# The GpSimd block-move DMAs that carry the squared gate-up tiles into the transposed layout, in both FFN halves

A Trainium2 kernel in raw Bass, reviewed for correctness before it was run.

## The reference

~~~python
import jax, jax.numpy as jnp
from jax import lax
import numpy as np
D_MODEL = 2048
BATCH = 1
SEQ = 256
DEPTH = 1
D_FF = 5632
CONV_WIDTH = 1024
CONV_K = 3
N_HEADS = 16
N_KV = 4
GROUP = N_HEADS // N_KV
HEAD_DIM = 64
ATTN_WIDTH = N_HEADS * HEAD_DIM
MIX_WIDTH = CONV_WIDTH + ATTN_WIDTH
KV_WIDTH = N_KV * HEAD_DIM
CMP_BLOCK = 32
CMP_STRIDE = 16
CMP_HIDDEN = 256
SLC_BLOCK = 64
SLC_TOPK = 16
N_LOCAL = 2
WINDOW = 512
Q_BLOCK = 128
N_GATES = 3
ROPE_THETA = 10000.0
EPS = 1e-6
NEG = -1e30
FORCE = 1e9
IN_WIDTH = 3 * CONV_WIDTH + ATTN_WIDTH + 6 * KV_WIDTH + N_GATES * N_HEADS
kernel_name = "hybrid_conv_nsa_macaron"
def rmsnorm(x, g):
    xf = x.astype(jnp.float32)
    y = xf * lax.rsqrt(jnp.mean(xf * xf, axis=-1, keepdims=True) + EPS)
    return (y * g.astype(jnp.float32)).astype(x.dtype)
def swiglu(h, wg, wu, wd):
    return (jax.nn.silu(h @ wg) * (h @ wu)) @ wd
def rope_tables(s):
    pos = jnp.arange(s, dtype=jnp.float32)
    inv = ROPE_THETA ** (-jnp.arange(0, HEAD_DIM, 2, dtype=jnp.float32) / HEAD_DIM)
    ang = pos[:, None] * inv[None, :]
    return jnp.cos(ang), jnp.sin(ang)
def apply_rope(x, cos, sin):
    x1, x2 = jnp.split(x, 2, axis=-1)
    c = cos[None, :, None, :]
    s = sin[None, :, None, :]
    return jnp.concatenate([x1 * c - x2 * s, x2 * c + x1 * s], axis=-1).astype(x.dtype)
def masked_softmax(s, mask):
    s = jnp.where(mask, s.astype(jnp.float32), NEG)
    return jax.nn.softmax(s, axis=-1) * mask
def short_conv_mixer(h, b_gate, c_gate, conv_w):
    u = c_gate * h
    y = lax.conv_general_dilated(
        u, conv_w[:, None, :].astype(u.dtype), window_strides=(1,),
        padding=[(CONV_K - 1, 0)], dimension_numbers=("NWC", "WIO", "NWC"),
        feature_group_count=CONV_WIDTH)
    return b_gate * y
def compress(tok, w1, w2, pe):
    s = tok.shape[1]
    n_cmp = (s - CMP_BLOCK) // CMP_STRIDE + 1
    idx = jnp.arange(n_cmp)[:, None] * CMP_STRIDE + jnp.arange(CMP_BLOCK)[None, :]
    blocks = tok[:, idx] + pe[None, None, :, None, :]
    hid = jax.nn.gelu(jnp.einsum('bnlhd,ldf->bnhf', blocks, w1))
    return jnp.einsum('bnhf,fd->bnhd', hid, w2)
def nsa_attention(q, kc, vc, ks, vs, kw, vw, gates):
    bsz, s = q.shape[0], q.shape[1]
    n_cmp = kc.shape[1]
    n_slc = s // SLC_BLOCK
    top_k = min(SLC_TOPK, n_slc)
    n_qb = s // Q_BLOCK
    q = (q * (HEAD_DIM ** -0.5)).reshape(bsz, s, N_KV, GROUP, HEAD_DIM)
    gates = gates.reshape(bsz, s, N_KV, GROUP, N_GATES)
    cmp_start = jnp.arange(n_cmp) * CMP_STRIDE
    cmp_end = cmp_start + CMP_BLOCK - 1
    slc_start = jnp.arange(n_slc) * SLC_BLOCK
    overlap = jnp.clip(jnp.minimum(cmp_start[:, None] + CMP_BLOCK, slc_start[None, :] + SLC_BLOCK)
                       - jnp.maximum(cmp_start[:, None], slc_start[None, :]), 0, None)
    overlap = overlap.astype(jnp.float32) / CMP_BLOCK
    ks_blk = ks.reshape(bsz, n_slc, SLC_BLOCK, N_KV, HEAD_DIM).transpose(0, 3, 1, 2, 4)
    vs_blk = vs.reshape(bsz, n_slc, SLC_BLOCK, N_KV, HEAD_DIM).transpose(0, 3, 1, 2, 4)
    kw_pad = jnp.pad(kw, ((0, 0), (WINDOW, 0), (0, 0), (0, 0)))
    vw_pad = jnp.pad(vw, ((0, 0), (WINDOW, 0), (0, 0), (0, 0)))
    bi = jnp.arange(bsz)[:, None, None, None]
    hi = jnp.arange(N_KV)[None, None, :, None]
    jblk = jnp.arange(n_slc)
    def block(c):
        s0 = c * Q_BLOCK
        qc = lax.dynamic_slice_in_dim(q, s0, Q_BLOCK, axis=1)
        gc = lax.dynamic_slice_in_dim(gates, s0, Q_BLOCK, axis=1)
        t = s0 + jnp.arange(Q_BLOCK)
        sc = jnp.einsum('bqhgd,bnhd->bqhgn', qc, kc)
        mc = (cmp_end[None, :] <= t[:, None])[None, :, None, None, :]
        pc = masked_softmax(sc, mc)
        o_cmp = jnp.einsum('bqhgn,bnhd->bqhgd', pc.astype(vc.dtype), vc)
        imp = jnp.einsum('bqhgn,nj->bqhj', pc, overlap)
        tb = t // SLC_BLOCK
        forced = (jblk[None, :] == 0) | ((jblk[None, :] <= tb[:, None])
                                         & (jblk[None, :] > tb[:, None] - N_LOCAL))
        valid = slc_start[None, :] <= t[:, None]
        imp = jnp.where(forced[None, :, None, :], FORCE, imp)
        imp = jnp.where(valid[None, :, None, :], imp, NEG)
        top_val, top_idx = lax.top_k(imp, top_k)
        sel_ok = top_val > 0.5 * NEG
        k_sel = ks_blk[bi, hi, top_idx]
        v_sel = vs_blk[bi, hi, top_idx]
        k_sel = k_sel.reshape(bsz, Q_BLOCK, N_KV, top_k * SLC_BLOCK, HEAD_DIM)
        v_sel = v_sel.reshape(bsz, Q_BLOCK, N_KV, top_k * SLC_BLOCK, HEAD_DIM)
        pos = top_idx[..., None] * SLC_BLOCK + jnp.arange(SLC_BLOCK)
        ms = sel_ok[..., None] & (pos <= t[None, :, None, None, None])
        ms = ms.reshape(bsz, Q_BLOCK, N_KV, 1, top_k * SLC_BLOCK)
        ss = jnp.einsum('bqhgd,bqhmd->bqhgm', qc, k_sel)
        ps = masked_softmax(ss, ms)
        o_slc = jnp.einsum('bqhgm,bqhmd->bqhgd', ps.astype(v_sel.dtype), v_sel)
        kwc = lax.dynamic_slice_in_dim(kw_pad, s0, Q_BLOCK + WINDOW, axis=1)
        vwc = lax.dynamic_slice_in_dim(vw_pad, s0, Q_BLOCK + WINDOW, axis=1)
        p = s0 - WINDOW + jnp.arange(Q_BLOCK + WINDOW)
        dist = t[:, None] - p[None, :]
        mw = ((dist >= 0) & (dist < WINDOW) & (p >= 0)[None, :])[None, :, None, None, :]
        sw = jnp.einsum('bqhgd,bkhd->bqhgk', qc, kwc)
        pw = masked_softmax(sw, mw)
        o_win = jnp.einsum('bqhgk,bkhd->bqhgd', pw.astype(vwc.dtype), vwc)
        o = gc[..., 0:1] * o_cmp + gc[..., 1:2] * o_slc + gc[..., 2:3] * o_win
        return o.reshape(bsz, Q_BLOCK, ATTN_WIDTH)
    out = lax.map(block, jnp.arange(n_qb))
    return out.transpose(1, 0, 2, 3).reshape(bsz, s, ATTN_WIDTH)
def hybrid_mixer(h, w_in, conv_w, cmp_k_w1, cmp_k_w2, cmp_k_pe, cmp_v_w1, cmp_v_w2,
                 cmp_v_pe, conv_out_norm, attn_out_norm, w_out, cos, sin):
    bsz, s, _ = h.shape
    proj = h @ w_in
    sizes = [CONV_WIDTH, CONV_WIDTH, CONV_WIDTH, ATTN_WIDTH] + [KV_WIDTH] * 6
    cuts = list(np.cumsum(sizes))
    (c_h, c_b, c_c, q, k_c, v_c, k_s, v_s, k_w, v_w, g) = jnp.split(proj, cuts, axis=-1)
    y_conv = short_conv_mixer(c_h, c_b, c_c, conv_w)
    hd = lambda a, n: a.reshape(bsz, s, n, HEAD_DIM)
    q = apply_rope(hd(q, N_HEADS), cos, sin)
    k_c = apply_rope(hd(k_c, N_KV), cos, sin)
    k_s = apply_rope(hd(k_s, N_KV), cos, sin)
    k_w = apply_rope(hd(k_w, N_KV), cos, sin)
    kc = compress(k_c, cmp_k_w1, cmp_k_w2, cmp_k_pe)
    vc = compress(hd(v_c, N_KV), cmp_v_w1, cmp_v_w2, cmp_v_pe)
    gates = jax.nn.sigmoid(g).reshape(bsz, s, N_HEADS, N_GATES)
    y_attn = nsa_attention(q, kc, vc, k_s, hd(v_s, N_KV), k_w, hd(v_w, N_KV), gates)
    y = jnp.concatenate([rmsnorm(y_conv, conv_out_norm), rmsnorm(y_attn, attn_out_norm)], axis=-1)
    return y @ w_out
def setup_inputs(seed: int = 0) -> dict:
    key = jax.random.key(seed)
    ks = jax.random.split(key, 24)
    f32 = jnp.float32
    nrm = lambda k, shape, scale: (jax.random.normal(k, shape, f32) * scale)
    gain = lambda k, n: 1.0 + 0.02 * jax.random.normal(k, (DEPTH, n), f32)
    L = DEPTH
    return {
        "x": jax.random.normal(ks[0], (BATCH, SEQ, D_MODEL), f32),
        "ffn1_norm": gain(ks[1], D_MODEL),
        "ffn1_wg": nrm(ks[2], (L, D_MODEL, D_FF), D_MODEL ** -0.5),
        "ffn1_wu": nrm(ks[3], (L, D_MODEL, D_FF), D_MODEL ** -0.5),
        "ffn1_wd": nrm(ks[4], (L, D_FF, D_MODEL), D_FF ** -0.5),
        "mix_norm": gain(ks[5], D_MODEL),
        "w_in": nrm(ks[6], (L, D_MODEL, IN_WIDTH), D_MODEL ** -0.5),
        "conv_w": nrm(ks[7], (L, CONV_K, CONV_WIDTH), CONV_K ** -0.5),
        "cmp_k_w1": nrm(ks[8], (L, CMP_BLOCK, HEAD_DIM, CMP_HIDDEN), (CMP_BLOCK * HEAD_DIM) ** -0.5),
        "cmp_k_w2": nrm(ks[9], (L, CMP_HIDDEN, HEAD_DIM), CMP_HIDDEN ** -0.5),
        "cmp_k_pe": nrm(ks[10], (L, CMP_BLOCK, HEAD_DIM), 0.1),
        "cmp_v_w1": nrm(ks[11], (L, CMP_BLOCK, HEAD_DIM, CMP_HIDDEN), (CMP_BLOCK * HEAD_DIM) ** -0.5),
        "cmp_v_w2": nrm(ks[12], (L, CMP_HIDDEN, HEAD_DIM), CMP_HIDDEN ** -0.5),
        "cmp_v_pe": nrm(ks[13], (L, CMP_BLOCK, HEAD_DIM), 0.1),
        "conv_out_norm": gain(ks[14], CONV_WIDTH),
        "attn_out_norm": gain(ks[15], ATTN_WIDTH),
        "w_out": nrm(ks[16], (L, MIX_WIDTH, D_MODEL), MIX_WIDTH ** -0.5),
        "ffn2_norm": gain(ks[17], D_MODEL),
        "ffn2_wg": nrm(ks[18], (L, D_MODEL, D_FF), D_MODEL ** -0.5),
        "ffn2_wu": nrm(ks[19], (L, D_MODEL, D_FF), D_MODEL ** -0.5),
        "ffn2_wd": nrm(ks[20], (L, D_FF, D_MODEL), D_FF ** -0.5),
        "final_norm": 1.0 + 0.02 * jax.random.normal(ks[21], (D_MODEL,), f32),
    }
def reference(x, ffn1_norm, ffn1_wg, ffn1_wu, ffn1_wd, mix_norm, w_in, conv_w,
              cmp_k_w1, cmp_k_w2, cmp_k_pe, cmp_v_w1, cmp_v_w2, cmp_v_pe,
              conv_out_norm, attn_out_norm, w_out, ffn2_norm, ffn2_wg, ffn2_wu,
              ffn2_wd, final_norm):
    cos, sin = rope_tables(x.shape[1])
    for i in range(DEPTH):
        x = x + 0.5 * swiglu(rmsnorm(x, ffn1_norm[i]), ffn1_wg[i], ffn1_wu[i], ffn1_wd[i])
        x = x + hybrid_mixer(rmsnorm(x, mix_norm[i]), w_in[i], conv_w[i],
                             cmp_k_w1[i], cmp_k_w2[i], cmp_k_pe[i],
                             cmp_v_w1[i], cmp_v_w2[i], cmp_v_pe[i],
                             conv_out_norm[i], attn_out_norm[i], w_out[i], cos, sin)
        x = x + 0.5 * swiglu(rmsnorm(x, ffn2_norm[i]), ffn2_wg[i], ffn2_wu[i], ffn2_wd[i])
    return rmsnorm(x, final_norm)
_drawn_inputs = setup_inputs
def setup_inputs(seed=0):
    import zlib
    import numpy as np
    out = dict(_drawn_inputs(seed))
    spreads = {}
    factors = {'ffn1_norm': 5.03,
     'cmp_k_pe': 5.458,
     'conv_out_norm': 5.827,
     'attn_out_norm': 5.85,
     'ffn2_norm': 8.0,
     'final_norm': 2.747}
    for name, (base, spread) in spreads.items():
        noise = np.random.default_rng([zlib.crc32(name.encode()), seed]).standard_normal(out[name].shape)
        drawn = base * np.exp(spread * noise) if base else spread * noise
        out[name] = __import__('jax').numpy.asarray(drawn.astype(out[name].dtype))
    for name, factor in factors.items():
        out[name] = (out[name] * factor).astype(out[name].dtype)
    return out
~~~

## The kernel before

This version passed the check below.

Parts that the change does not touch are left out, as marked.

~~~python
import concourse.bass as bass
from concourse import mybir
from contextlib import ExitStack
F32 = mybir.dt.float32
F32R = mybir.dt.float32r
BF16 = mybir.dt.bfloat16
ALU = mybir.AluOpType
ACT = mybir.ActivationFunctionType
AX = mybir.AxisListType
P = 128
TOK = 256
NT = TOK // P
DM = 2048
FF = 5632
CH = 512
KD = DM // P
KF = FF // P
NFC = FF // CH
NDC = DM // CH
GK = 2
SLOTS = 4
CONV = 1024
CT = CONV // P
HEADS, KV, GRP, HD = 16, 4, 4, 64
CMP_BLOCK, CMP_STRIDE, CMP_HID = 32, 16, 256
NCMP = (TOK - CMP_BLOCK) // CMP_STRIDE + 1
NCP = 16
SQ = 32
QB = P // SQ
EPS = 1e-6
BIG = 1e30
JD = KD // GK
JF = KF // GK
JH = CT // GK
FFN_GROUPS = 2 * NFC * JD + NDC * JF
MIX0 = FFN_GROUPS
N_IN = 11
IN_COL = [4096, 3072, 3584, 4608, 5120, 2560, 512, 2048, 0, 1536, 1024]
KC, Q0, Q1, KS, KW, CC_UP, CH_UP, CC_LO, CH_LO, CB_UP, CB_LO = range(N_IN)
GU_AT = 3
# ... lines 41 to 52 left out
MIX_ORDER = mixer_order()
AT = {key: MIX0 + n for n, key in enumerate(MIX_ORDER)}
FFN0 = [0, MIX0 + len(MIX_ORDER)]
END = FFN0[1] + FFN_GROUPS
OUT0 = AT[("out", 1), 0]
WARM = [9, 11]
TICK0 = AT[("in", CH_UP), 4]
UNITS = NT * KV
PARK_AT = [AT[("in", Q0), 0] + 2 * n for n in range(2 * NDC)]
BACK_AT = [OUT0 - 1 + n for n in range(2 * NDC)]
# ... lines 63 to 68 left out
GATE_COL = 5632
NG = 3 * HEADS
CONV_K_ORDER = [2, 3, 0, 1]
V_FFN1, V_MIX, V_FFN2, V_CONVW, V_GC, V_GA, V_PEK, V_PEV, NVEC = 0, 16, 32, 48, 72, 80, 88, 104, 120
C_ID, C_CAUSAL, C_CMASK, C_BMASK, C_VALID, C_COS, C_SIN, C_ONE = 0, 128, 256, 288, 292, 294, 422, 550
NCONST = 551
RS_FFN1, RS_MIX, RS_CONV, RS_ATT, RS_FFN2, RS_FINAL = range(6)
TICKS = GRP * (UNITS - 1) + 10
# ... lines 77 to 114 left out
def build_program(nc, a, out):
    USE, EXTRA, seen = mixer_banks()
    X_USE = {4: (0, NDC, seen[4]), 5: (0, NDC, seen[5])}
# ... lines 118 to 129 left out
    x_parked = nc.dram_tensor("x_parked", (NT, P, DM), F32, kind="Internal").ap().rearrange("t p d -> p t d")
# ... lines 131 to 168 left out
    gu = sb("gu", [P, NT, CH])
    gu_sq = sb("gu_sq", [P, NT, CH])
    gu_raw = sb("gu_raw", [P, NT, QB, CH // QB])
    at[0] = zone
# ... lines 173 to 239 left out
    def cv(c):
        return p_h[:, c % 2, c // 2 * TOK:c // 2 * TOK + TOK]
    def cv_pair(n):
        return p_h[:, :, n * TOK:n * TOK + TOK]
    ctx = ExitStack()
    with ctx:
        ps = ctx.enter_context(nc.psum_tensor("ps", [P, 8, CH], F32))
        sem = lambda n: ctx.enter_context(nc.semaphore(n))
        landed = [sem(f"landed{s}") for s in range(SLOTS)]
        hi_ready = sem("hi_ready")
        lo_ready = sem("lo_ready")
        group_done = sem("group_done")
        x_half_landed = sem("x_half_landed")
        x_landed = [sem(f"x_landed{n}") for n in range(NDC)]
        warm_ready = sem("warm_ready")
        warm_done = sem("warm_done")
        ident_landed = sem("ident_landed")
        gains_landed = sem("gains_landed")
        consts_landed = sem("consts_landed")
        small_landed = sem("small_landed")
        gate_w_landed = sem("gate_w_landed")
        g_fin_landed = sem("g_fin_landed")
        masks_ready = sem("masks_ready")
        vecs_full = sem("vecs_full")
        vecs_ready = sem("vecs_ready")
        full = {b: sem(f"bank_full{b}") for b in (4, 5, 6, 7)}
        free = {b: sem(f"bank_free{b}") for b in (4, 5, 6, 7)}
        operand_hi = sem("operand_hi")
        ssq_done = sem("ssq_done")
        var_done = sem("var_done")
        root_done = sem("root_done")
        rs_done = sem("rs_done")
        silu_done = sem("silu_done")
        gu_done = sem("gu_done")
        gu_squares = sem("gu_squares")
        gu_moving = sem("gu_moving")
        gu_moved = sem("gu_moved")
        gu_hi = sem("gu_hi")
        gu_lo = sem("gu_lo")
        resid_done = sem("resid_done")
        proj_done = sem("proj_done")
        q_roped = sem("q_roped")
        kvd_ready = sem("kvd_ready")
        ks_roped = sem("ks_roped")
        pads_zero = sem("pads_zero")
        blk_ready = sem("blk_ready")
        blk_hi_ready = sem("blk_hi_ready")
        blk_lo_ready = sem("blk_lo_ready")
        gates_scaled = sem("gates_scaled")
        gate_w_hi = sem("gate_w_hi")
        gate_w_lo = sem("gate_w_lo")
        gates_exp = sem("gates_exp")
        mins_ready = sem("mins_ready")
        x_stored = sem("x_stored")
        x_back = [sem(f"x_back{n}") for n in range(NDC)]
        qT_ready = sem("qT_ready")
        q_hi_ready = sem("q_hi_ready")
        q_lo_ready = sem("q_lo_ready")
        k_hi_ready = sem("k_hi_ready")
        v_hi_ready = sem("v_hi_ready")
        v_lo_ready = sem("v_lo_ready")
        gates_ready = sem("gates_ready")
        rsum_ready = sem("rsum_ready")
        p_scaled = sem("p_scaled")
        pT_hi_ready = sem("pT_hi_ready")
        half_shifted = sem("half_shifted")
        pc_scaled = sem("pc_scaled")
        att_sq_ready = sem("att_sq_ready")
        att_sq_sum = sem("att_sq_sum")
        aT_hi_ready = sem("aT_hi_ready")
        aT_lo_ready = sem("aT_lo_ready")
        u_ready = sem("u_ready")
        tap0_ready = sem("tap0_ready")
        conv_ready = sem("conv_ready")
        ysq_ready = sem("ysq_ready")
        ysum_ready = sem("ysum_ready")
        pool_step = sem("pool_step")
        ycT_hi_ready = sem("ycT_hi_ready")
        ycT_lo_ready = sem("ycT_lo_ready")
        gelu_in = sem("gelu_in")
        gelu_exp = sem("gelu_exp")
        hid_ready = sem("hid_ready")
        cdiff_ready = sem("cdiff_ready")
        cexp_ready = sem("cexp_ready")
        y_att_ready = sem("y_att_ready")
        first_tile_done = sem("first_tile_done")
        final_ssq = [sem(f"final_ssq{t}") for t in range(NT)]
        final_var = [sem(f"final_var{t}") for t in range(NT)]
        final_root = [sem(f"final_root{t}") for t in range(NT)]
        final_rs = [sem(f"final_rs{t}") for t in range(NT)]
        xg_ready = sem("xg_ready")
        final_act = sem("final_act")
        final_dve = sem("final_dve")
        stored = sem("stored")
        act_step = sem("act_step")
        dve_step = sem("dve_step")
        def landed_value(c, i=None, per=0):
            extra = sum(AT[("cmp",), j] <= c and AT[("cmp",), j] % SLOTS == c % SLOTS for j in range(JD))
            return count(16 * (c // SLOTS + 1 + extra), i, 16 * per // SLOTS)
        block = ctx.enter_context(nc.Block())
        @block.sync
        def _(sp):
            def load(c, src, i=None, per=0, halves=None):
                if c >= SLOTS:
                    sp.wait_ge(lo_ready, count(c - SLOTS + 1, i, per))
                s = c % SLOTS
                if halves is None:
                    sp.dma_start(raw[:, s, :, :], src).then_inc(landed[s], 16)
                else:
                    sp.dma_start(raw[:, s, :, 0:CMP_HID], halves[0]).then_inc(landed[s], 16)
                    sp.dma_start(raw[:, s, :, CMP_HID:CH], halves[1]).then_inc(landed[s], 16)
            def load_x(n):
                lo = n * CH
                if n == 0:
                    lo = CH // 2
                    sp.dma_start(x[:, :, 0:lo], x_in[:, :, 0:lo]).then_inc(x_half_landed, 16)
                sp.dma_start(x[:, :, lo:n * CH + CH], x_in[:, :, lo:n * CH + CH]).then_inc(x_landed[n], 16)
            def ffn(f):
                c = FFN0[f]
                for j in range(JD):
                    if f == 0 and j % 2 == 0:
                        load_x(j // 2)
                    load(c + j, wg[f][:, GK * j:GK * j + GK, 0:CH])
                c += JD
                for j in range(JD):
                    load(c + j, wu[f][:, GK * j:GK * j + GK, 0:CH])
                c += JD
                with sp.Fori(0, NFC - 1) as i:
                    for j in range(JD):
                        load(c + j, wg[f][:, GK * j:GK * j + GK, bass.ds(i * CH + CH, CH)], i, 2 * JD)
                    for j in range(JD):
                        load(c + JD + j, wu[f][:, GK * j:GK * j + GK, bass.ds(i * CH + CH, CH)], i, 2 * JD)
                c += 2 * JD * (NFC - 1)
                for n in range(NDC):
                    if f == 1 and n == 1:
                        sp.wait_ge(group_done, c)
                        sp.dma_start(g_fin[:, :], a["final_norm"].partition_broadcast(P)).then_inc(g_fin_landed, 16)
                    for j in range(JF):
                        load(c + JF * n + j, wd[f][:, GK * j:GK * j + GK, n * CH:n * CH + CH])
            ffn(0)
            for (job, j), c in AT.items():
                if c in PARK_AT:
                    n, t = divmod(PARK_AT.index(c), NT)
                    cols = slice(n * CH, n * CH + CH)
                    sp.wait_ge(resid_done, 2 * (n + 1))
                    sp.dma_start(x_parked[:, t, cols], x[:, t, cols]).then_inc(x_stored, 16)
                if c in BACK_AT:
                    n, t = divmod(BACK_AT.index(c), NT)
                    cols = slice(n * CH, n * CH + CH)
                    bank, u = USE["QK", NT * HEADS - 1]
                    sp.wait_ge(full[bank], u + 1)
                    sp.dma_start(x[:, t, cols], x_parked[:, t, cols]).then_inc(x_back[n], 16)
                k = slice(GK * j, GK * j + GK)
                if job[0] == "in":
                    load(c, w_in[:, k, IN_COL[job[1]]:IN_COL[job[1]] + CH])
                elif job[0] == "cmp":
                    load(c, None, halves=(w1[0][:, k, :], w1[1][:, k, :]))
                else:
                    half, n = divmod(job[1], NDC)
                    k = GK * (JH + j if half else CONV_K_ORDER[j])
                    load(c, w_out[:, k:k + GK, n * CH:(n + 1) * CH])
            ffn(1)
            for t in range(NT):
                for h in range(2):
                    for q in range(2):
                        sp.wait_ge((final_dve, final_act)[h], 2 * t + q + 1)
                        cols = slice((2 * h + q) * CH, (2 * h + q + 1) * CH)
                        sp.dma_start(y_out[:, t, cols], y_fin[:, t, cols]).then_inc(stored, 16)
            sp.wait_ge(stored, 16 * 4 * NT)
        @block.gpsimd
        def _(pool):
            small = [(V_MIX, KD, a["mix_norm"].rearrange("l (k p) -> (l k) p", p=P)),
                     (V_FFN2, KD, a["ffn2_norm"].rearrange("l (k p) -> (l k) p", p=P)),
                     (V_CONVW, 3 * CT, a["conv_w"].rearrange("l w (k p) -> (l w k) p", p=P)),
                     (V_GC, CT, a["conv_out_norm"].rearrange("l (k p) -> (l k) p", p=P)),
                     (V_GA, CT, a["attn_out_norm"].rearrange("l (k p) -> (l k) p", p=P)),
                     (V_PEK, KD, a["cmp_k_pe"].rearrange("l (k w) d -> (l k) (w d)", w=2)),
                     (V_PEV, KD, a["cmp_v_pe"].rearrange("l (k w) d -> (l k) (w d)", w=2))]
            pool.wait_ge(hi_ready, JD - 2)
            pool.dma_start(consts[:, P:NCONST], a["shape_consts"][:, P:NCONST]).then_inc(consts_landed, 16)
            for row, n, src in small:
                pool.dma_start(vec_rows[row:row + n, :], src).then_inc(small_landed, 16)
            for half in range(2):
                pool.dma_start(w2k[:, :, half, :], w2[0]).then_inc(small_landed, 16)
            pool.dma_start(w2v[:, :, :], w2[1]).then_inc(small_landed, 16)
            pool.wait_ge(ident_landed, 16)
            pool.wait_ge(consts_landed, 16)
            pool.tensor_copy(ident_b[:, :], ident)
            for br in range(2):
                pool.tensor_copy(causal_b[:, br, :], consts[:, C_CAUSAL:C_CAUSAL + P])
            cm = consts[:, C_CMASK:C_CMASK + NT * NCP].rearrange("p (t n) -> p t n", t=NT)
            for t in range(NT):
                ins = pool.tensor_copy(cmask_b[:, t, :, :], cm[:, t, :].unsqueeze(1).to_broadcast([P, HEADS, NCP]))
            ins.then_inc(masks_ready, 1)
            def gu_blocks(f, n, i=None):
                pool.wait_ge(gu_squares, count(NFC * f + n + 1, i, 1))
                pool.sem_inc(gu_moving, 1)
                for a_ in range(QB):
                    for c_ in range(QB):
                        pool.dma_start(gu_raw[c_ * SQ:c_ * SQ + SQ, :, a_, :],
                                       gu_sq[a_ * SQ:a_ * SQ + SQ, :, c_ * P:c_ * P + P]).then_inc(gu_moved, 16)
            def ffn(f):
                with pool.Fori(0, NFC - 1) as i:
                    gu_blocks(f, 0, i)
                gu_blocks(f, NFC - 1)
            ffn(0)
            pool.wait_ge(group_done, MIX0)
            pool.memset(blk_f, 0.0).then_inc(pads_zero, 1)
            def weigh(m):
                t, h = divmod(m, HEADS)
                u, r = divmod(m, GRP)
                nk = (t + 1) * P
                if m == 0:
                    pool.wait_ge(gates_ready, 1)
                pool.wait_ge(rsum_ready, m + 1)
                for br in range(2):
                    p = prob[:, u % 2, r, br * nk:br * nk + nk]
                    ins = pool.tensor_scalar(p, p, sums[:, m, br:br + 1], gate[:, t, h, 1 + br:2 + br], ALU.mult,
                                             ALU.mult)
                ins.then_inc(p_scaled, 1)
            for m in range(NT * HEADS):
                weigh(m)
            ysq = lambda c: uT[:, c:c + 2, 0:TOK]
            pool.wait_ge(ysq_ready, 2)
            pool.tensor_tensor(ysq(4), ysq(4), ysq(6), ALU.add).then_inc(pool_step, 1)
            pool.wait_ge(ysq_ready, 4)
            pool.tensor_tensor(ysq(0), ysq(0), ysq(2), ALU.add).then_inc(pool_step, 1)
            pool.wait_ge(pool_step, 2)
            pool.tensor_tensor(ysq(0), ysq(0), ysq(4), ALU.add).then_inc(ysum_ready, 1)
            pool.wait_ge(att_sq_ready, 2)
            pool.tensor_tensor(att_sq[:, 0:4, :], att_sq[:, 0:4, :], att_sq[:, 4:8, :], ALU.add).then_inc(pool_step, 1)
            pool.wait_ge(pool_step, 3)
            pool.tensor_tensor(att_sq[:, 0:2, :], att_sq[:, 0:2, :], att_sq[:, 2:4, :], ALU.add).then_inc(att_sq_sum, 1)
            ffn(1)
        @block.tensor
        def _(pe):
            mm = nc.tensor.matmul
            def group(c, i, per, hi, lo, k, banks, first, last, tiles=range(NT), signal=group_done):
                pe.wait_ge(lo_ready, count(c + 1, i, per))
                s = c % SLOTS
                for kk in range(GK):
                    for t, bank in enumerate(banks):
                        if t not in tiles:
                            continue
                        o = ps[:, bank, :]
                        x_hi = hi[:, k + kk, t * P:t * P + P]
                        x_lo = lo[:, k + kk, t * P:t * P + P]
                        mm(o, x_hi, w_hi[:, s, kk, :], start=first and kk == 0, stop=False)
                        mm(o, x_hi, w_lo[:, s, kk, :], start=False, stop=False)
                        ins = mm(o, x_lo, w_hi[:, s, kk, :], start=False, stop=last and kk == GK - 1)
                if signal is not None:
                    ins.then_inc(signal, 1)
            def compressed_group(c, j):
                pe.wait_ge(lo_ready, c + 1)
                s = c % SLOTS
                for kk in range(GK):
                    for v in range(2):
                        o = ps[:, 4 + v, 0:CMP_HID]
                        b = blk_st[:, GK * j + kk, v, :, :].rearrange("p s n -> p (s n)")
                        cols = slice(v * CMP_HID, (v + 1) * CMP_HID)
                        mm(o, b, w_hi[:, s, kk, cols], start=j == 0 and kk == 0, stop=False)
                        ins = mm(o, b, w_lo[:, s, kk, cols], start=False, stop=j == JD - 1 and kk == GK - 1)
                ins.then_inc(group_done, 1)
            def job(c, n, hi, lo, pair, i=None, per=0, after={}, before={}, ends=True):
                for j in range(n):
                    for f in before.get(j, ()):
                        f()
                    group(c + j, i, per, hi, lo, GK * j, [2 * pair, 2 * pair + 1], j == 0, ends and j == n - 1)
                    for f in after.get(j, ()):
                        f()
            def to_bank(bank, n, i=None, per=0):
                if n:
                    pe.wait_ge(free[bank], count(n, i, per))
            def transposes(bank, pieces):
                for o, src in pieces:
                    ins = pe.transpose(ps[:, bank, o:o + P], src, ident)
                ins.then_inc(full[bank], 1)
            def x_transposes(which, n):
                if which == 0:
                    pe.wait_ge(x_half_landed if n == 0 else x_landed[n], 16)
                else:
                    pe.wait_ge(resid_done, 2 * (NDC * (1 if which == 1 else 3) - NDC + n + 1))
                for b in range(2):
                    if which == n == 0 and b == 1:
                        pe.wait_ge(gains_landed, 16)
                        pe.transpose(ps[:, 6, 0:KD], vec_rows[0:KD, :], consts[0:KD, 0:KD]).then_inc(vecs_full, 1)
                        pe.wait_ge(x_landed[0], 16)
                    to_bank(4 + b, operand_use(which, b, n))
                    transposes(4 + b, [(kk * TOK + t * P, x[:, t, (4 * n + 2 * b + kk) * P:][:, 0:P])
                                       for kk in range(2) for t in range(NT)])
            def x_operand(which, j):
                pe.wait_ge(free[4 + j % 2], operand_use(which, j % 2, j // 2) + 1)
            def vector_transposes():
                pe.wait_ge(small_landed, 16 * 10)
                pe.transpose(ps[:, 7, 0:NVEC], vec_rows[0:NVEC, :], consts[0:NVEC, 0:NVEC]).then_inc(vecs_full, 1)
            def warm_up(n):
                for _ in range(WARM[n]):
                    ins = mm(ps[:, 7, :], junk[:, 0:P], junk[:, 0:CH], start=True, stop=True)
                ins.then_inc(warm_done, 1)
                pe.wait_ge(warm_done, n + 1)
            def ffn(f):
                which = 0 if f == 0 else 2
                c = FFN0[f]
                before = {j: [lambda j=j: x_operand(which, j)] for j in range(JD)}
                if f == 0:
                    x_transposes(0, 0)
                    warm_up(1)
                    after = {2 * n - 2: [lambda n=n: x_transposes(0, n)] for n in range(1, NDC)}
                else:
                    after = {3: [lambda: x_transposes(2, NDC - 1)]}
                job(c, JD, hT_hi, hT_lo, 0, after=after, before=before)
                c += JD
                job(c, JD, hT_hi, hT_lo, 1)
                c += JD
                with pe.Fori(0, NFC - 1) as i:
                    pe.wait_ge(silu_done, count(2 * (NFC * f + 1), i, 2))
                    job(c, JD, hT_hi, hT_lo, 0, i, 2 * JD)
                    pe.wait_ge(gu_done, count(2 * (NFC * f + 1), i, 2))
                    job(c + JD, JD, hT_hi, hT_lo, 1, i, 2 * JD)
                c += 2 * JD * (NFC - 1)
                pe.wait_ge(silu_done, 2 * NFC * (f + 1))
                for n in range(NDC):
                    if n == 0:
                        before = {0: [lambda: pe.wait_ge(gu_lo, NFC * f + NFC - 1)],
                                  JF - 2: [lambda: pe.wait_ge(gu_lo, NFC * f + NFC)]}
                        after = {}
                        if f == 0:
                            after[6] = [vector_transposes]
                    else:
                        before = {}
                        if n == 1:
                            pe.wait_ge(gu_done, 2 * NFC * (f + 1))
                        if f == 0:
                            after = {3: [lambda: x_transposes(1, n - 1)]}
                        else:
                            after = {3: [lambda: pe.wait_ge(resid_done, 2 * (3 * NDC + n))]}
                    last = f == 1 and n == NDC - 1
                    job(c + JF * n, JF - SLOTS * last, guT_hi, guT_lo, n % 2, before=before, after=after,
                        ends=not last)
                    if last:
                        for t in range(NT):
                            for j in range(JF - SLOTS, JF):
                                ends = j == JF - 1
                                signal = group_done if t == NT - 1 else first_tile_done if ends else None
                                group(c + JF * n + j, None, 0, guT_hi, guT_lo, GK * j, [2, 3], False, ends,
                                      tiles=[t], signal=signal)
            def q_transposes(n):
                bank, u = USE["q", n]
                pe.wait_ge(q_roped, NT * (n // 2 + 1))
                to_bank(bank, u)
                transposes(bank, [(kk * TOK + t * P, p_q[:, t, (2 * n + kk) * P:][:, 0:P])
                                  for kk in range(2) for t in range(NT)])
            def kvd_transposes(n):
                bank, u = USE["kvd", n]
                pe.wait_ge(kvd_ready, NT)
                to_bank(bank, u)
                transposes(bank, [(kk * TOK + t * P, kvd[:, t, n // 2, 2 * (n % 2) + kk, :])
                                  for kk in range(2) for t in range(NT)])
            def gates():
                bank, u = USE["gates",]
                pe.wait_ge(gate_w_lo, 1)
                to_bank(bank, u)
                for k in range(KD):
                    o, g = ps[0:2 * NG, bank, 0:TOK], wg_st[:, k, :, :].rearrange("p s g -> p (s g)")
                    mm(o, g, hT_hi[:, k, :], start=k == 0, stop=False)
                    ins = mm(o, g, hT_lo[:, k, :], start=False, stop=k == KD - 1)
                ins.then_inc(full[bank], 1)
            def gate_transposes():
                bank, u = USE["gatesT",]
                to_bank(bank, u)
                for t in range(NT):
                    ins = pe.transpose(ps[:, bank, 2 * t * NG:2 * t * NG + 2 * NG], gT[0:2 * NG, t * P:t * P + P],
                                       consts[0:2 * NG, 0:2 * NG])
                ins.then_inc(full[bank], 1)
            def kT_transposes(br):
                bank, u = USE["kT", br]
                pe.wait_ge(ks_roped, br + 1)
                to_bank(bank, u)
                transposes(bank, [(jp * TOK + t * P, k_rot[:, t, br, jp * P:jp * P + P])
                                  for jp in range(2) for t in range(NT)])
            def scores(m):
                t, h = divmod(m, HEADS)
                j, r = divmod(h, GRP)
                jp, par = divmod(j, 2)
                nk = (t + 1) * P
                bank, u = USE["QK", m]
                if m == 0:
                    pe.wait_ge(masks_ready, 1)
                    pe.wait_ge(q_lo_ready, 4)
                    for br in range(2):
                        kT_bank, kT_u = USE["kT", br]
                        pe.wait_ge(free[kT_bank], kT_u + 1)
                to_bank(bank, u)
                o = ps[:, bank, 0:2 * nk].rearrange("p (b n) -> p b n", b=2)
                q = q_st[:, jp * GRP + r, par, t * P:t * P + P]
                mm(o, q, k_hi[:, j, :, 0:nk], start=True, stop=False)
                mm(o[:, :, nk - P:nk], ident_b[:, :], causal_b[:, :, :], start=False, stop=False)
                mm(o, q, k_lo[:, j, :, 0:nk], start=False, stop=True).then_inc(full[bank], 1)
            def prob_transposes(u, f):
                nk = (u // KV + 1) * P
                bank, use = USE["PT", u, f]
# ... lines 641 to 820 left out
        def _(act):
# ... lines 822 to 875 left out
            def gu_operand(f, n, i=None):
                act.wait_ge(gu_moved, count(16 * QB * QB * (NFC * f + n + 1), i, 16 * QB * QB))
                k = 4 * n
                dst = guT_hi[:, k:k + 4, :] if i is None else guT_hi[:, bass.ds(i * 4 + k, 4), :]
                act.activation(dst.rearrange("p k (g s) -> p k g s", s=SQ),
                               gu_raw[:, :, :, :].rearrange("p t a (k s) -> p k (t a) s", s=SQ),
                               ACT.Copy).then_inc(gu_hi, 1)
            def ffn(f):
# ... lines 884 to 1174 left out
        def _(dve):
# ... lines 1176 to 1192 left out
            OP_X = {0: 0, 1: 2 * NDC, 2: 2 * (2 * NDC)}
# ... lines 1194 to 1206 left out
            def variance(phase, width, ssq_count, cols=NDC):
                dve.wait_ge(ssq_done, ssq_count)
                if cols > 1:
                    seq(nc.vector.tensor_reduce(var[:, phase, :], ssq[:, phase, :, 0:cols], axis=AX.X, op=ALU.add))
                    src = var[:, phase, :]
                else:
                    src = ssq[:, phase, :, 0]
                nc.vector.tensor_scalar(var[:, phase, :], src, 1.0 / width, EPS, ALU.mult,
                                        ALU.add).then_inc(var_done, 1)
            def inverse_root(phase):
                dve.wait_ge(root_done, phase + 1)
# ... lines 1218 to 1225 left out
            def gu_operand(f, n, i=None):
                dve.wait_ge(gu_hi, count(NFC * f + n + 1, i, 1))
                k = 4 * n
                sl = slice(k, k + 4) if i is None else bass.ds(i * 4 + k, 4)
                split = lambda u: u.rearrange("p k (g s) -> p k g s", s=SQ)
                tt(split(guT_lo[:, sl, :]), gu_raw[:, :, :, :].rearrange("p t a (k s) -> p k (t a) s", s=SQ),
                   split(guT_hi[:, sl, :].bitcast(F32)), ALU.subtract).then_inc(gu_lo, 1)
            def gu_transpose(f, n, i=None):
                dve.wait_ge(gu_done, count(2 * (NFC * f + n + 1), i, 2))
                for t in range(NT):
                    ins = nc.vector.transpose(gu_sq[:, t, :].rearrange("p (c k s) -> p c k s", c=QB, s=SQ),
                                              gu[:, t, :].rearrange("p (k c s) -> p c k s", c=QB, s=SQ))
                ins.then_inc(gu_squares, 1)
            def residual(n, done, pair, scale):
                dve.wait_ge(group_done, done)
                for t in range(NT):
                    xs = x[:, t, n * CH:n * CH + CH]
                    stt(out=xs, in0=ps[:, 2 * pair + t, :], scalar=scale(t), in1=xs,
                        op0=ALU.mult, op1=ALU.add).then_inc(resid_done, 1)
            half = lambda t: 0.5
            def final_gains(n):
# ... lines 1247 to 1282 left out
            def rope(x_lo, x_hi, x_all, s_lo, s_hi, s_all, cos, sin, shape_half, shape_all, last_out=None,
# ... lines 1284 to 1287 left out
                if last_out is None:
                    return tt(x_all, x_all, s_all, ALU.add)
                return tt(last_out, last_in(x_all), last_in(s_all), ALU.add)
            def rope_q(half, t, part):
                dve.wait_ge(proj_done, projections(Q0 + half))
# ... lines 1293 to 1299 left out
                else:
                    seq(tt(v, v, cos_t[:, t, :].unsqueeze(1).to_broadcast([P, n, HD]), ALU.mult))
                    tt(v, v, s, ALU.add).then_inc(q_roped, 1)
                    dve.wait_ge(q_roped, NT * half + t + 1)
            def rope_kc(t):
# ... lines 1305 to 1353 left out
            def blocks(v, h):
# ... lines 1355 to 1363 left out
                pos = vecs[:, pe_col:pe_col + 8].unsqueeze(2).unsqueeze(3).to_broadcast([P, 8, KV, NCMP])
                tt(o, toks[:, :, :, h:h + NCMP, 0], pos, ALU.add).then_inc(blk_ready, 1)
            def gate_weights():
                dve.wait_ge(gate_w_hi, 1)
# ... lines 1368 to 1373 left out
            def gates_in():
# ... lines 1375 to 1379 left out
                for t in range(NT):
                    ins = tt(flat[:, t, :], flat[:, t, :], both[:, t, 1, :], ALU.add)
                seq(ins)
                for t in range(NT):
# ... lines 1384 to 1387 left out
            def gates_den():
                dve.wait_ge(gates_exp, 1)
                seq(nc.vector.tensor_scalar(den[:, :, :, :], den[:, :, :, :], 1.0, None, ALU.add))
                nc.vector.reciprocal(gate[:, :, :, :], den[:, :, :, :]).then_inc(gates_ready, 1)
            def score_min(m):
# ... lines 1393 to 1406 left out
            def attended(u):
# ... lines 1408 to 1413 left out
                y = yT[:, 2 * j:2 * j + 2, t * P:t * P + P]
                seq(tt(shifted[:, :, :], shifted[:, :, :], y, ALU.add))
                o = ps[:, bank, :].rearrange("p (q two m) -> p two q m", two=2, m=P)
                tt(y[0:HD, :, :], o[0:HD, 0, :, :], shifted[0:HD, :, :], ALU.add)
                tt(y[HD:P, :, :], o[HD:P, 1, :, :], shifted[HD:P, :, :], ALU.add).then_inc(free[bank], 1)
                if u == UNITS - 1:
                    dve.wait_ge(free[bank], use + 1)
# ... lines 1421 to 1435 left out
            def conv_tap(n, tap):
                bank, u = USE["cu", n]
                dve.wait_ge(free[bank], u + 1)
                for c in (2 * n, 2 * n + 1):
# ... lines 1440 to 1442 left out
                    ins = stt(out=cv(c), in0=uT[:, c, tap:tap + TOK], scalar=vecs[:, k:k + 1], in1=cv(c),
                              op0=ALU.mult, op1=ALU.add)
                seq(ins)
            def conv_gate(n):
# ... lines 1447 to 1457 left out
            def conv_variance():
                bank, u = USE["css",]
                dve.wait_ge(full[bank], u + 1)
                nc.vector.tensor_scalar(var[:, RS_CONV, :], ps[:, bank, 0:NT], 1.0 / CONV, EPS, ALU.mult,
                                        ALU.add).then_inc(var_done, 1)
                dve.wait_ge(var_done, RS_CONV + 1)
                dve.sem_inc(free[bank], 1)
            def att_variance():
                bank, u = USE["ass",]
                dve.wait_ge(full[bank], u + 1)
                nc.vector.tensor_scalar(var[:, RS_ATT, :], ps[:, bank, 0:NT], 1.0 / CONV, EPS, ALU.mult,
                                        ALU.add).then_inc(var_done, 1)
                dve.wait_ge(var_done, RS_ATT + 1)
                dve.sem_inc(free[bank], 1)
            hx, hq = hid[:, 0, 0:CMP_HID], hid[:, 1, 0:CMP_HID]
            def gelu_cube():
                dve.wait_ge(gelu_in, 1)
                for v in range(2):
                    half = slice(v * HD, v * HD + HD)
                    ins = tt(hx[half, :], ps[half, 4 + v, 0:CMP_HID], hx[half, :], ALU.add)
                seq(ins)
                seq(tt(hq, hx, hx, ALU.mult))
                seq(nc.vector.tensor_scalar(hq, hq, 0.044715, 1.0, ALU.mult, ALU.add))
                tt(hq, hq, hx, ALU.mult).then_inc(gelu_in, 1)
            def gelu_out():
                dve.wait_ge(gelu_exp, 1)
                seq(nc.vector.tensor_scalar(hq, hq, 1.0, None, ALU.add))
                seq(nc.vector.reciprocal(hq, hq))
                tt(hx, hx, hq, ALU.mult).then_inc(hid_ready, 1)
# ... lines 1487 to 1522 left out
            def compressed_coef(t):
                dve.wait_ge(cexp_ready, 1)
                seq(nc.vector.tensor_reduce(csum[:, t, :], pc[:, t, :, :], axis=AX.X, op=ALU.add))
                seq(tt(csum[:, t, :], csum[:, t, :], den[:, t, :, 0], ALU.mult))
                seq(nc.vector.reciprocal(csum[:, t, :], csum[:, t, :]))
# ... lines 1528 to 1622 left out
            for t in range(NT):
# ... lines 1624 to 1628 left out
                stt(out=xs, in0=ps[:, 2 + t, :], scalar=0.5, in1=xs, op0=ALU.mult,
                    op1=ALU.add).then_inc(resid_done, 1)
                dve.wait_ge(resid_done, 8 * NDC - NT + t + 1)
                tt(y_fin[:, t, DM - CH:DM], xs, g_fin[:, DM - CH:DM], ALU.mult).then_inc(xg_ready, 1)
                dve.wait_ge(final_ssq[t], 1)
                v = var[:, RS_FINAL, t:t + 1]
                seq(nc.vector.tensor_reduce(v, ssq[:, RS_FINAL, t, :], axis=AX.X, op=ALU.add))
                nc.vector.tensor_scalar(v, v, 1.0 / DM, EPS, ALU.mult, ALU.add).then_inc(final_var[t], 1)
                dve.wait_ge(final_root[t], 1)
                nc.vector.reciprocal(rs[:, RS_FINAL, t:t + 1], v).then_inc(final_rs[t], 1)
# ... lines 1639 to 1664 left out
_INS = ['x', 'ffn1_norm', 'ffn1_wg', 'ffn1_wu', 'ffn1_wd', 'mix_norm', 'w_in', 'conv_w', 'cmp_k_w1', 'cmp_k_w2',
        'cmp_k_pe', 'cmp_v_w1', 'cmp_v_w2', 'cmp_v_pe', 'conv_out_norm', 'attn_out_norm', 'w_out', 'ffn2_norm',
        'ffn2_wg', 'ffn2_wu', 'ffn2_wd', 'final_norm']
def kernel(**inputs):
# ... lines 1669 to 1674 left out
    for name in _INS + ["shape_consts"]:
        v = shape_constants() if name == "shape_consts" else _np.ascontiguousarray(inputs[name])
        arrays[f"in_{name}_dram"] = v
        args[name] = nc.dram_tensor(f"in_{name}_dram", v.shape, _mybir.dt.from_np(v.dtype), kind="ExternalInput").ap()
    out = nc.dram_tensor("out_0_dram", (1, TOK, DM), _mybir.dt.from_np(_np.dtype("float32")),
# ... lines 1680 to 1684 left out
~~~

## The change

The SwiGLU product `gu` is transposed on the Vector engine in 32×32 squares, and sixteen SBUF-to-SBUF DMAs per chunk then move the squares across partitions into `gu_raw`. ScalarE and VectorE split `gu_raw` into the hi and lo operands of the down projection. The change issues these block moves from the GpSimd queue as accumulating DMAs with `accum_op=ALU.add`, so each square is added into its place in `gu_raw`. Semaphores, shapes and the loop over the eleven FFN chunks stay as they were.

~~~diff
--- before.py
+++ after.py
@@ -436,9 +436,9 @@
                 pool.sem_inc(gu_moving, 1)
                 for a_ in range(QB):
                     for c_ in range(QB):
                         pool.dma_start(gu_raw[c_ * SQ:c_ * SQ + SQ, :, a_, :],
-                                       gu_sq[a_ * SQ:a_ * SQ + SQ, :, c_ * P:c_ * P + P]).then_inc(gu_moved, 16)
+                                       gu_sq[a_ * SQ:a_ * SQ + SQ, :, c_ * P:c_ * P + P], accum_op=ALU.add).then_inc(gu_moved, 16)
             def ffn(f):
                 with pool.Fori(0, NFC - 1) as i:
                     gu_blocks(f, 0, i)
                 gu_blocks(f, NFC - 1)
~~~

## The check

The check is the build for the chip, then a run in the instruction-level simulator with its race detector on. The run must end, and the outputs must be finite and agree with the reference within bounds. The ways it can end:

A. it passes
B. a data race: two accesses to the same memory (SBUF, PSUM or DRAM) that nothing orders, a PSUM bank conflict among them
C. a semaphore race: a wait that different increments can meet, or an increment or clear that is not ordered with a wait and can change what the wait sees
D. deadlock or hang: instructions wait on each other for ever, whether the build finds the cycle, the simulator stops, or the run times out
E. NaN or inf turns up in an output or on the way
F. wrong values: finite, but they differ from the reference by more than the check allows
G. a read of memory that was never written or still holds another tile's data, or an access out of bounds
H. the build refuses the kernel: no space, an operand or instruction that the hardware rules do not allow, or a check of the builder such as low-precision accumulation
I. the chip stops the program with an error

## The review, before the run

**What the changed DMA now does.** `gu_raw[c_ * SQ:..., :, a_, :]` was overwritten; with `accum_op=ALU.add` it becomes `gu_raw + gu_sq`. The destination is therefore also an input, and its old contents matter. This place deserves the least trust.

**Initial contents of `gu_raw`.** It is allocated with `gu` and `gu_sq` just before `at[0] = zone`, so it lies in the region the mixer tensors reuse later. In the shown code its only writer is `gu_blocks`, and its only readers are the two `gu_operand` functions.
- No memset of it appears on any engine in the shown code. The pool's only memset is `pool.memset(blk_f, 0.0)`, after `ffn(0)`.
- On chunk 0 of the first FFN the accumulate reads bytes that have probably never been written. The simulator holds NaN there, and NaN plus a finite value is NaN.
- The NaN goes into `guT_hi` through `ACT.Copy` and into `guT_lo` through the subtract. The down matmul then spreads it into `ps`, and `residual` adds it into `x`.
- An aliased scratch buffer in the elided lines could have covered these bytes. `gu_raw` is 2·4·128·4 = 4096 bytes per partition. In the shown code `junk` is used only to column 512, so it covers at most 2 KiB at fp32 and would not suffice.

**Later chunks.** Suppose the start were zero. There are NFC = 11 chunks per FFN and `gu_raw` has a single buffer. Nothing clears it between trips of `pool.Fori(0, NFC - 1)`. Chunk n would hold the sum of chunks 0..n, so `guT_hi` and `guT_lo` would be running prefix sums. At the start of `ffn(1)` the bytes hold whatever the mixer left in the zone. Finite starting data would therefore still give plainly wrong values, and a pass is ruled out either way.

**Ordering.**
- Within a chunk, the sixteen (a_, c_) pairs name disjoint regions: c_ picks the partitions and a_ the third index. No two accumulates share bytes, so the lost-update hazard in the Trainium skill's "DMA: Bandwidth & Descriptors" does not arise.
- Between chunks, the DMA increments `gu_moved` and ACT waits for 16·16·(n+1). ACT increments `gu_hi`, and VectorE waits on it before reading `gu_raw`. A later `gu_transpose` increments `gu_squares`, for which the pool waits. The old version already needed this chain for write-after-write and write-after-read, and it passed. The new destination read happens with the same DMA, so the chain covers it too.
- `gu_sq` is still only read, behind `gu_squares`.

**Semaphore counts.** There are sixteen DMAs of +16 per chunk, 256 in all, which matches `16 * QB * QB`. `gu_squares` and `gu_moving` are unchanged. No wait is starved, so no hang is expected.

**Build rules.** Accumulate is allowed only on the GpSimd software path, and these DMAs are issued by `pool.dma_start`. Both sides are [32, 2, 128] and no dtype appears in either `sb` call, so no cast is indicated. The partition comes from dim 0 only. An SBUF destination for an accumulate is described as working. A builder limit on this form remains a small risk.

**NaN or uninitialised read.** The fault is a read of unwritten memory, but this is raw code with fixed addresses. The simulator represents unwritten memory as NaN, so the first visible failure should be a NaN in the DMA result or in the ACT copy of `gu_raw`.

Chances: A 1%, B 4%, C 1%, D 1%, E 64%, F 12%, G 11%, H 5%, I 1%.

Forecast: E

## The result

The version read memory that it had not written, or went out of bounds.

~~~text
RuntimeError: Attempt to read data for sbuf tensor gu_raw_73 (id: 30) accessed memory that's uninitialized
~~~

## Why

**The fault.** The changed call in `gu_blocks` ends with `gu_sq[a_ * SQ:a_ * SQ + SQ, :, c_ * P:c_ * P + P], accum_op=ALU.add).then_inc(gu_moved, 16)`. Without `accum_op` the DMA only writes its destination. With it, the DMA also reads `gu_raw[c_ * SQ:c_ * SQ + SQ, :, a_, :]`, adds the source and writes the sum back. The Trainium skill's "DMA: Bandwidth & Descriptors" describes an accumulate in this way.

**Order of events, first FFN, first chunk.**
1. VectorE writes `gu_sq` with `nc.vector.transpose` and raises `gu_squares`.
2. GpSimd passes `pool.wait_ge(gu_squares, ...)` and issues its first block move, with `a_` = 0 and `c_` = 0. The destination is `gu_raw[0:32, :, 0, :]`.
3. In the printed code nothing has written those bytes. The only writer of `gu_raw` there is this group of sixteen DMAs.
4. The add needs the old contents, so never-written memory is read. The tool names `gu_raw_73` and "memory that's uninitialized".

The other readers of `gu_raw` in the printed code are the two `gu_operand` functions, on ScalarE and VectorE. Both come after the moves: ScalarE waits on `gu_moved`, VectorE on `gu_hi`. Those reads are the same in the version that passed, where the sixteen plain writes fill all of `gu_raw` first. The destination read of the accumulate is the only read that the change adds.

**The repair.** No separate repair run is shown. The smallest one is to delete `, accum_op=ALU.add`. This gives back the earlier version, which passed the check. It is a cure, because each chunk again replaces the previous one and the old contents stop being an input.

**What would only silence the check.** One memset of `gu_raw` before `ffn(0)` should remove the uninitialised read of the first chunk in the first FFN but leave wrong values (not run). Each FFN makes NFC = 5632 / 512 = 11 trips over one `gu_raw`, and nothing printed clears it between them. Write G0, G1, … for the chunks in order. The buffer would hold G0, then G0 + G1, and at the eleventh chunk the sum of all eleven. The second FFN would start from whatever is in those bytes after the mixer. Clearing the buffer before every chunk, after the VectorE read of the previous one, could give right values with the add kept (not run). It buys nothing, since the sixteen moves of a chunk have disjoint destinations and there is nothing to accumulate.

**What has nothing to do with it.** The semaphore totals are unchanged: 16 DMAs of 16 make 256 per chunk, which matches `16 * QB * QB`. The chain through `gu_squares`, `gu_moved`, `gu_hi` and `gu_lo` is untouched. The queue is also the right one, because accumulate is tied to the GpSimd path and these calls are `pool.dma_start`.

**What the evidence does not settle.** The message names the tensor but no instruction, engine, address or trip. The destination read of the first block move is the earliest candidate. The message does not exclude that the simulator complained at a later read, such as ScalarE's copy of a NaN sum. Some allocation lines are not printed, so which other tensors share bytes with `gu_raw` is not shown either.

## On a chip

Yes, it would do harm: the DMA adds into old bytes, so the first chunk carries leftover SBUF contents and, even from zero, every later chunk of an FFN is a running sum, which gives wrong numbers in the down projection. This rests on the code (eleven trips over one `gu_raw` that nothing printed clears) and on the statement in the Trainium skill's "DMA: Bandwidth & Descriptors" that an accumulate reads its destination; no chip run is shown.

## The review in hindsight

The review named the cause and chose another letter. It found that the destination had become an input, that `gu_blocks` is the only writer in the shown code, and that the first chunk "reads bytes that have probably never been written". That is the failure the tool reported.

The step that went wrong is the last one: "The fault is a read of unwritten memory, but this is raw code with fixed addresses." From there it assumed that an unwritten read would pass unremarked until a NaN appeared in a result, and gave E 64% and G 11%. Nothing printed says that fixed addresses exempt a tensor from the uninitialised-read check. In the code the order is plain: the read of the destination comes before any sum exists, so a check on the read comes ahead of a check on the value.

One smaller flaw: it says `junk` "covers at most 2 KiB" because it is used only to column 512 in the shown code. Use bounds what is read from `junk`, not how large it is.

The prefix-sum argument was sound and correctly ruled out a pass. Closing the semaphore counts and the disjoint destinations was right too.

## What to carry to other kernels

When a plain copy becomes an accumulate, treat the destination as an input: find what writes it before the first trip and what resets it before every later trip. If the first answer is nothing and the destination is in SBUF, expect the simulator to report an uninitialised read of that tensor, in hand-addressed code as well. An initial memset alone is not a cure where a single buffer is used again on every trip, since the contents then become running sums. Unchanged semaphore counts say nothing about this.
